# A change to a kernel

A Trainium2 kernel in raw Bass. Each change is traced through the code before it is run; then its result is given, and at the end why.

## The inputs

From the reference program:

~~~python
D_MODEL = 1024
BATCH = 1
SEQ = 128
DEPTH = 2
DEC_BATCH = 1
DEC_SEQ = 512
PAST_LEN = 128
GRID_W = 64
N_HEADS = 16
N_KV_HEADS = 4
HEAD_DIM = D_MODEL // N_HEADS
AXIS_DIM = HEAD_DIM // 2
ROPE_THETA = 10000.0
Q_BLOCK = 128
N_ATTN_LAYERS = (DEPTH + 1) // 2
N_CONV_LAYERS = DEPTH // 2
CONV_W = 3
PEER_HEADS = 8
N_KEYS = 128
N_EXPERTS = N_KEYS * N_KEYS
D_KEY = 256
D_KEY_HALF = D_KEY // 2
PEER_TOPK = 16
TOK_BLOCK = 128
N_MOD = 6
EPS = 1e-6
kernel_name = "hybrid_dit_gqa_shortconv_peer_step"
_drawn_inputs = setup_inputs
def setup_inputs(seed: int = 0) -> dict:
    key = jax.random.key(seed)
    ks = jax.random.split(key, 24)
    f32 = jnp.float32
    D = D_MODEL
    nrm = lambda k, shape, s: jax.random.normal(k, shape, f32) * s
    qkv_cols = (N_HEADS + 2 * N_KV_HEADS) * HEAD_DIM
    return {
        "x_prompt": nrm(ks[0], (BATCH, SEQ, D), 1.0),
        "x_sample": nrm(ks[1], (DEC_BATCH, DEC_SEQ, D), 1.0),
        "cache_k": nrm(ks[2], (DEC_BATCH, N_ATTN_LAYERS, PAST_LEN, N_KV_HEADS, HEAD_DIM), 1.0),
        "cache_v": nrm(ks[3], (DEC_BATCH, N_ATTN_LAYERS, PAST_LEN, N_KV_HEADS, HEAD_DIM), 1.0),
        "c": nrm(ks[4], (DEC_BATCH, D), 1.0),
        "c_ctx": nrm(ks[5], (D,), 1.0),
        "w_ada": nrm(ks[6], (DEPTH, D, N_MOD * D), 0.5 * D ** -0.5),
        "b_ada": nrm(ks[7], (DEPTH, N_MOD * D), 0.02),
        "norm_mix": 1.0 + nrm(ks[8], (DEPTH, D), 0.02),
        "norm_ffn": 1.0 + nrm(ks[9], (DEPTH, D), 0.02),
        "norm_final": 1.0 + nrm(ks[10], (D,), 0.02),
        "w_qkv": nrm(ks[11], (N_ATTN_LAYERS, D, qkv_cols), D ** -0.5),
        "q_gain": 1.0 + nrm(ks[12], (N_ATTN_LAYERS, HEAD_DIM), 0.02),
        "k_gain": 1.0 + nrm(ks[13], (N_ATTN_LAYERS, HEAD_DIM), 0.02),
        "w_o": nrm(ks[14], (N_ATTN_LAYERS, N_HEADS * HEAD_DIM, D), (N_HEADS * HEAD_DIM) ** -0.5),
        "w_bcx": nrm(ks[15], (N_CONV_LAYERS, D, 3 * D), D ** -0.5),
        "conv_w": nrm(ks[16], (N_CONV_LAYERS, CONV_W, D), CONV_W ** -0.5),
        "conv_b": nrm(ks[17], (N_CONV_LAYERS, D), 0.02),
        "w_conv_out": nrm(ks[18], (N_CONV_LAYERS, D, D), D ** -0.5),
        "w_pq": nrm(ks[19], (DEPTH, D, PEER_HEADS * D_KEY), D ** -0.5),
        "sub_keys": nrm(ks[20], (DEPTH, PEER_HEADS, 2, N_KEYS, D_KEY_HALF), D_KEY_HALF ** -0.5),
        "u_exp": nrm(ks[21], (DEPTH, N_EXPERTS, D), D ** -0.5),
        "v_exp": nrm(ks[22], (DEPTH, N_EXPERTS, D), PEER_HEADS ** -0.5),
    }
def setup_inputs(seed=0):
    import zlib
    import numpy as np
    out = dict(_drawn_inputs(seed))
    spreads = {}
    factors = {'cache_k': 5.233,
     'cache_v': 4.45,
     'norm_mix': 2.99,
     'norm_ffn': 4.348,
     'norm_final': 8.329,
     'q_gain': 8.0,
     'k_gain': 2.833,
     'conv_b': 27.588}
    for name, (base, spread) in spreads.items():
        noise = np.random.default_rng([zlib.crc32(name.encode()), seed]).standard_normal(out[name].shape)
        drawn = base * np.exp(spread * noise) if base else spread * noise
        out[name] = __import__('jax').numpy.asarray(drawn.astype(out[name].dtype))
    for name, factor in factors.items():
        out[name] = (out[name] * factor).astype(out[name].dtype)
    return out
~~~

## The kernel

This version passes the check below. Parts that the changes do not touch are left out, as marked.

~~~python
import math
import numpy as np
import concourse.bass as bass
from concourse import mybir
P = 128
ALU = mybir.AluOpType
ACT = mybir.ActivationFunctionType
F32 = mybir.dt.float32
F32R = mybir.dt.float32r
U32 = mybir.dt.uint32
AX_X = mybir.AxisListType.X
D = 1024
DJ = D // P
NS = 512
NP = 128
NT = NS + NP
TT = NT // P
DEPTH = 2
HEADS, KVH, HD = 16, 4, 64
GRID_W = 64
PH, NKEY, TOPK = 8, 128, 16
HC = PH * 2
# ... lines 23 to 25 left out
RAW = 4
NB_E = NKEY
TG = 16
GROUP = 8
N_ADA, N_QKV, N_WO, N_PQ, N_BCX, N_CO = 48, 12, 8, 16, 24, 8
STREAM = [("ada", N_ADA), ("qkv", N_QKV), ("wo", N_WO), ("pq", N_PQ), ("ada1", N_ADA), ("dense0", 2 * NB_E),
          ("bcx", N_BCX), ("co", N_CO), ("pq1", N_PQ), ("dense1", 2 * NB_E)]
RAW_AT, SPLIT_AT, PROJ_AT = {}, {}, {}
_raw = _split = _proj = 0
for _name, _n in STREAM:
    RAW_AT[_name], SPLIT_AT[_name], PROJ_AT[_name] = _raw, _split, _proj
# ... lines 37 to 41 left out
OH_BLOCKS = 16
LEAD, BETWEEN = (12, 20), 12
SEG = [[LEAD[l] + t * (OH_BLOCKS + BETWEEN) for t in range(TT - 1)] for l in range(DEPTH)]
OH_AT = [{SEG[l][t] + j: t * OH_BLOCKS + j for t in range(TT - 1) for j in range(OH_BLOCKS)} for l in range(DEPTH)]
# ... lines 46 to 48 left out
    at = []
# ... lines 50 to 59 left out
C_MEAN, C_HEAD, C_SWAP, C_ID, C_IOTA, C_COS, C_SIN, C_SEL = 0, 128, 256, 384, 512, 640, 1152, 1664
C_ALL = 1672
def hybrid_step(nc, xT, cond, consts, wstream, bada, gains, hgain, convp, kcache, vcache, subk,
                u_exp, v_exp, u_blocks, v_blocks, g_dram, ge_dram, x_dram, yT, k_new, v_new):
    off = [16512]
    def sb(name, shape, dt, at=None):
        size = int(np.prod(shape[1:])) * 4
        if at is None:
            at = off[0]
            off[0] += size
        return nc.alloc_sbuf_tensor_at(name, shape, dt, offset=at), at
    X, at_X = sb("X", [P, DJ, NT], F32)
    H, at_H = sb("H", [P, DJ, NT], F32)
    HH, at_HH = sb("HH", [P, DJ, NT], F32R)
    HL, _ = sb("HL", [P, DJ, NT], F32R)
    BIG, at_BIG = sb("BIG", [P, HC, NT], F32)
    RW, _ = sb("RW", [P, RAW, DJ, P], F32)
    SH, _ = sb("SH", [P, 2, DJ, P], F32R)
    SL, _ = sb("SL", [P, 2, DJ, P], F32R)
    SK, _ = sb("SK", [P, HC, NKEY], F32)
    CO, _ = sb("CO", [P, C_ALL], F32)
    CAND, at_CAND = sb("CAND", [P, PH, TOPK, TOPK], F32)
    WK, at_WK = sb("WK", [P, HC, NKEY], F32)
    HTOK, _ = sb("HTOK", [P, D], F32)
    ACC, _ = sb("ACC", [P, D], F32)
    small, _ = sb("small", [P, 768], F32)
    at_small = [off[0] - 3072]
    def tiny(name, n, dt=F32, shape=None):
        t, _ = sb(name, shape or [P, n], dt, at=at_small[0])
        at_small[0] += 32 * -(-n // 8)
        return t
    CS = tiny("CS", 16, shape=[P, DJ, 2])
    M = tiny("M", 192, shape=[P, DEPTH, N_ADA, 2])
    GS = tiny("GS", 64, shape=[P, DEPTH, 2, DJ, 2])
    BA = tiny("BA", 96, shape=[P, DEPTH, N_ADA])
    GN = tiny("GN", 40, shape=[P, 5, DJ])
    HG = tiny("HG", 10)
    CV = tiny("CV", 32, shape=[P, DJ, 4])
    EP = tiny("EP", 1)
    MX = tiny("MX", 2)
    NB = tiny("NB", 2)
# ... lines 101 to 106 stand in the diff
    IF, _ = sb("IF", [P, HC, TOPK], F32)
    TS, _ = sb("TS", [P, PH, TOPK], F32)
    PO, _ = sb("PO", [P, PH, TOPK], U32)
    AB, _ = sb("AB", [P, 2, PICKS], U32)
    ABF, _ = sb("ABF", [P, 2, PICKS], F32)
    I12, _ = sb("I12", [P, 2, PICKS], F32)
    EI, _ = sb("EI", [P, PICKS], U32)
    G, _ = sb("G", [P, PH, TOPK], F32)
    AA, _ = sb("AA", [P, PICKS], F32)
    WW, _ = sb("WW", [P, PICKS], F32)
    MR, _ = sb("MR", [P, 2, 2 * P], F32)
    CS4, _ = sb("CS4", [P, DJ, 32], F32)
    QB, _ = sb("QB", [P, 2, NT], F32, at=at_CAND)
# ... lines 120 to 126 stand in the diff
    GB = [sb(f"GB{k}", [P, NS // TG, GROUP, TG], F32, at=at)[0] for k, at in enumerate((at_BIG + 16384, at_HH))]
    GL, _ = sb("GL", [P, 4, NS], F32, at=at_BIG + 32768)
    WH, _ = sb("WH", [P, 4, NS], F32R, at=at_CAND)
    WL, _ = sb("WL", [P, 4, NS], F32R, at=at_WK)
    SQ, _ = sb("SQ", [P, 2, NT], F32, at=at_H)
    RN, _ = sb("RN", [P, 2, NT], F32, at=at_H + 2 * NT * 4)
    TR, _ = sb("TR", [P, 2, NS], F32, at=at_H + 4 * NT * 4)
    PR = [sb(f"PR{k}", [P, 2, NT], F32, at=at_H + at * NT * 4)[0] for k, at in enumerate((1, 5))]
# ... lines 135 to 140 stand in the diff
    RR, _ = sb("RR", [P, NT], F32, at=at_CAND + 2560)
    PS = nc.alloc_psum_tensor("PS", [P, 8, 512], F32)
    PSf = PS[:].rearrange("p b n -> p (b n)")
# ... lines 144 to 150 stand in the diff
        return ap.rearrange("p (b n) -> p b n", b=2)
    PIECES = ((NS, NT, 0), (0, NT // 2, 1), (NT // 2, NS, 1))
    MEAN, HEADM, SWAP, ID = (CO[:, c:c + P] for c in (C_MEAN, C_HEAD, C_SWAP, C_ID))
    IOTA = CO[:, C_IOTA:C_IOTA + NKEY]
# ... lines 155 to 157 left out
    sem = nc.alloc_semaphore
    x_in, small_in, const_in, cache_in = sem("x_in"), sem("small_in"), sem("const_in"), sem("cache_in")
    sk_in = sem("sk_in")
    raw_in = [sem(f"raw_in{k}") for k in range(RAW)]
    raw_used = sem("raw_used")
    hi_done = sem("hi_done")
    proj_done = sem("proj_done")
    evac_done = sem("evac_done")
    eps_done, cs_done, mod_done = sem("eps_done"), sem("cs_done"), sem("mod_done")
    row_copied, row_turned = sem("row_copied"), sem("row_turned")
    sq_done, var_done, rt_done, xn_done = sem("sq_done"), sem("var_done"), sem("rt_done"), sem("xn_done")
    h_done, hl_done = sem("h_done"), sem("hl_done")
    hsq_done, hvar_done, hrt_done, hq_done, hrot_done, hrope_done = (
        sem(n) for n in ("hsq_done", "hvar_done", "hrt_done", "hq_done", "hrot_done", "hrope_done"))
    score_done, nb_done, exp_done, p_done, pt_done, ptc_done, pv_done, o_done = (
# ... lines 173 to 179 stand in the diff
    sm_in, sm_out = sem("sm_in"), sem("sm_out")
# ... lines 181 to 184 left out
    a_done, g_done, acc_done, yt_done, peer_done = (
# ... lines 186 to 192 stand in the diff
    gb_in = [sem(f"gb_in{k}") for k in range(2)]
# ... lines 194 to 200 left out
    v_prod = sem("v_prod")
    v_acc = sem("v_acc")
    NORMS = [("mod", 0), ("peer", 0), ("mod", 1), ("peer", 1), ("final", 0)]
    UNITS = [(c, qt) for c in range(DJ) for qt in range(TT)]
# ... lines 205 to 219 stand in the diff
    def _(sp):
# ... lines 221 to 225 left out
        sp.dma_start(CV[:], convp).then_inc(small_in, 16)
        sp.dma_start(X[:], xT).then_inc(x_in, 16)
# ... lines 228 to 239 left out
        def experts(l):
# ... lines 241 to 300 left out
    def _(pool):
# ... lines 302 to 308 left out
        def experts(l):
            s0 = SPLIT_AT[f"dense{l}"]
            def low(r):
                if r < 2 * NB_E:
                    pool.wait_ge(hi_done, s0 + r + 1)
                    nc.gpsimd.tensor_tensor(SL[:, r % 2], RW[:, r % RAW], SH[:, r % 2].bitcast(F32),
                                            ALU.subtract).then_inc(raw_used, 1)
            def gather(table, first, p):
                n = l * 2 * PICKS + first + p
                pool.wait_ge(row_used, n + 1)
                pool.sem_inc(rows_asked)
                nc.gpsimd.indirect_dma_start(
                    ROWS[:, n % RING], None, table[l],
                    bass.IndirectOffsetOnAxis(ap=EI[:, p:p + 1], axis=0)).then_inc(row_in[n % RING], 16)
            low(0)
            for n in range(NB_E):
                low(n + 1)
                if n + 1 == PICK_AT[l][0]:
                    pool.wait_ge(ei_done, l + 1)
                for p in range(PICKS):
                    if PICK_AT[l][p] == n + 1:
                        gather(u_exp, 0, p)
            for n in range(NB_E):
                low(NB_E + n + 1)
                for p in range(PICKS):
                    if VPICK_AT[p] == n + 1:
                        gather(v_exp, PICKS, p)
# ... lines 336 to 342 left out
    def _(pe):
        mm = nc.tensor.matmul
        def modulation(name, first=0, end=N_ADA):
            g0 = RAW_AT[name] // RAW
            n0 = N_ADA // 2 * int(name == "ada1")
            def rows(i, h):
                for k in (2 * h, 2 * h + 1):
                    pe.wait_ge(raw_in[k], i * 16 + 16 * (g0 + 1))
                pe.wait_ge(row_copied, i * 2 + (n0 + h + 1))
                for j in range(DJ):
                    g = j % 4
                    last = mm(PSf[32 * g:32 * g + 32, 2560 + h * 1024:2816 + h * 1024].rearrange(
                        "p (k n) -> p k n", k=2), CS4[:, j], RW[:, 2 * h:2 * h + 2, j], start=(j < 4), stop=(j >= 4))
                last.then_inc(raw_used, 2)
            def turn(i, h):
                pe.wait_ge(row_copied, i * 2 + (n0 + h + 3))
                for k in range(2):
                    last = mm(PSf[:, bass.ds(i * (2 * RAW) + (6 * 512 + 4 * h + 2 * k), 2)],
                              MR[:, h, k * P:(k + 1) * P], SEL, start=True, stop=True)
                last.then_inc(row_turned, 1)
            i0, i1 = first // RAW, end // RAW
            rows(i0, 0)
            rows(i0, 1)
            turn(i0, 0)
            with pe.Fori(i0 + 1, i1) as i:
                rows(i, 0)
                turn(i - 1, 1)
# ... lines 370 to 414 stand in the diff
                pe.wait_ge(hrt_done, c)
            for b in range(2):
                last = mm(PS[:, 4 + b, 0:NT // 2], HEADM, SQ[:, c % 2, b * (NT // 2):(b + 1) * (NT // 2)],
                          start=True, stop=True)
            last.then_inc(hvar_done, 1)
        def swap_axes(c):
            pe.wait_ge(hq_done, c + 1)
# ... lines 422 to 434 stand in the diff
            c, qt = UNITS[n]
            if n > 0:
                pe.wait_ge(exp_done, 2 * n)
            keys = [(0, BIG[:, 8 + c // 4, 0:NS]), (NS, KC[:, c // 4])] if qt < 4 else [(0, BIG[:, 8 + c // 4, NS:NT])]
# ... lines 439 to 454 left out
        def values(n):
# ... lines 456 to 460 left out
            for kt in range(k):
                for half in range(2):
# ... lines 463 to 465 left out
                    elif kt < 4:
                        val = BIG[:, 10 + m, kt * P + a:kt * P + b]
                    else:
                        val = VC[:, m * P + a:m * P + b]
                    last = mm(PSf[a:b, 3584:3584 + P], val, PT[:, half, kt * P:(kt + 1) * P],
# ... lines 471 to 476 stand in the diff
            if n > 0:
                values(n - 1)
            turn(n, 0)
# ... lines 480 to 486 stand in the diff
                par = k % 2
                pe.wait_ge(evac_done, 2 + PROJ_AT[name] + k + 1)
                pe.wait_ge(sc_done, 2 + l * HC + k - 1)
                for slot, t in enumerate(SLOT_TILE):
# ... lines 491 to 506 stand in the diff
            last.then_inc(ht_ps, 1)
            if l == 0:
                pe.wait_ge(sc_done, 2 + HC)
                modulation("ada1", 0, N_ADA)
# ... lines 511 to 519 left out
            def quad(g):
                n, par = l * (NS // 4) + g, g % 2
                pe.wait_ge(oh_ready, n + 1)
# ... lines 523 to 529 stand in the diff
                pe.wait_ge(gelu_done, l * NB_E + n + 1)
                for j in range(DJ):
                    for q, (w, a) in enumerate(((SH, HH), (SH, HL), (SL, HH))):
                        last = mm(PS[:, n % 2], w[:, n % 2, j], a[:, j, 0:NS],
                                  start=(j == 0 and q == 0), stop=(j == DJ - 1 and q == 2))
                last.then_inc(a_prod, 1)
            def v_products(i):
                for k in range(4):
                    pe.wait_ge(raw_used, i * 4 + (r0 + NB_E + k + 1))
# ... lines 539 to 556 left out
            with pe.Fori(1, NB_E // 4 - 1) as i:
# ... lines 558 to 596 stand in the diff
                act.wait_ge(mod_done, 2)
            for j in range(DJ):
                act.wait_ge(xn_done, n * DJ + j + 1)
                if n == 4:
                    nc.scalar.activation(H[:, j], H[:, j], ACT.Copy, scale=GN[:, 4, j:j + 1]).then_inc(y_done, 1)
                    continue
                f = n % 2
                for s, (a, b) in enumerate(((NS, NT), (0, NS))):
                    nc.scalar.activation(H[:, j, a:b], H[:, j, a:b], ACT.Identity,
                                         scale=GS[:, n // 2, f, j, s:s + 1],
                                         bias=M[:, n // 2, 3 * f * DJ + j, s:s + 1])
                act.drain()
                nc.scalar.copy(HH[:, j], H[:, j]).then_inc(h_done, 1)
        def copy_rows(name, first=0, end=N_ADA):
            n0 = N_ADA // 2 * int(name == "ada1")
            with act.Fori(first // RAW, end // RAW) as i:
                for h in range(2):
                    act.wait_ge(raw_used, i * RAW + (RAW_AT[name] + 2 * h + 2))
                    act.wait_ge(row_turned, i * 2 + (n0 + h + 1))
                    nc.scalar.copy(MR[:, h], PSf[:, 2560 + h * 1024:2816 + h * 1024]).then_inc(row_copied, 1)
        act.sem_inc(row_copied, 2)
        act.wait_ge(eps_done, 1)
# ... lines 619 to 628 stand in the diff
        act.dma_start(VC[:], vcache).then_inc(cache_in, 16)
        def head_squares(c):
            act.wait_ge(evac_done, 2 + c + 1)
            if c > 1:
                act.wait_ge(hvar_done, c - 1)
            nc.scalar.square(SQ[:, c % 2], BIG[:, c]).then_inc(hsq_done, 1)
        def head_roots(c):
            act.wait_ge(hvar_done, c + 1)
# ... lines 637 to 650 stand in the diff
        def out_high(n):
            c, qt = UNITS[n]
            act.wait_ge(pv_done, n + 1)
            nc.scalar.copy(HH[:, c, qt * P:(qt + 1) * P], PSf[:, 3584:3584 + P]).then_inc(o_done, 1)
# ... lines 655 to 674 left out
                turned(n - 1)
# ... lines 676 to 690 stand in the diff
                scores_out(k)
            act.wait_ge(ht_ps, l + 1)
            nc.scalar.copy(HTOK[:], PSf[:, 1024:2048]).then_inc(ht_done, 1)
# ... lines 694 to 697 left out
            def high(r):
                act.wait_ge(raw_in[r % RAW], 16 * (g0 + r // RAW + 1))
# ... lines 700 to 706 left out
            def gelu(n):
# ... lines 708 to 710 left out
                nc.scalar.activation(GE[:, n % 4], PS[:, n % 2], ACT.Gelu_apprx_tanh).then_inc(gelu_done, 1)
            def layout(g):
# ... lines 713 to 717 left out
                    act.wait_ge(gw_done[tg % 2], 16 * (tg // 2))
# ... lines 719 to 724 stand in the diff
            def picks_out(t):
                act.wait_ge(pick_ps, l * 4 + t + 1)
                nc.scalar.copy(PK[:, t % 2].rearrange("p q t -> p (q t)"), PSf[:, 1024:1024 + 3 * P]).then_inc(pick_done, 1)
            def w_high(n):
                if n < NB_E:
                    act.wait_ge(w_done, l * NB_E + n + 1)
                    if n >= 4:
                        act.wait_ge(v_prod, l * NB_E + n - 3)
                    nc.scalar.copy(WH[:, n % 4], GL[:, n % 4]).then_inc(wh_done, 1)
            high(0)
            for n in range(NB_E):
# ... lines 736 to 739 left out
                    gelu(n - 1)
# ... lines 741 to 746 stand in the diff
                    w_high(n - (NB_E - 2))
            gelu(NB_E - 1)
            for n in range(NB_E):
# ... lines 750 to 752 left out
                if n == 0:
# ... lines 754 to 767 stand in the diff
        act.wait_ge(out_done, 48)
    @block.vector
    def _(dve):
        v = nc.vector
        def modulation(l):
            name = "ada1" if l else "ada"
            dve.wait_ge(row_turned, 2 + N_ADA // 2 * (l + 1))
            v.tensor_tensor(M[:, l], PSf[:, 3072:3072 + 96].rearrange("p (c s) -> p c s", s=2),
                            BA[:, l].unsqueeze(2).to_broadcast([P, N_ADA, 2]), ALU.add)
            dve.drain()
            for f in range(2):
                last = v.scalar_tensor_tensor(GS[:, l, f], M[:, l, (3 * f + 1) * DJ:(3 * f + 2) * DJ], 1.0,
                                              GN[:, 2 * l + f].unsqueeze(2).to_broadcast([P, DJ, 2]), ALU.add, ALU.mult)
            last.then_inc(mod_done, 1)
        def norm(n):
# ... lines 783 to 805 stand in the diff
                if k > 1:
                    dve.wait_ge(sc_ps, l * HC + k - 1)
                v.tensor_copy(halves(QB[:, k % 2]), ps_halves(k % 2)).then_inc(evac_done, 1)
        def gate_scalar(i, k, l, s):
            return M[:, l].rearrange("p c s -> p (c s)")[:, bass.ds(i * (2 * RAW) + (2 * 2 * DJ + 2 * k + s), 1)]
        def residual_out(name, n):
            with dve.Fori(0, n // RAW) as i:
                for k in range(RAW):
                    dve.wait_ge(proj_done, i * RAW + (PROJ_AT[name] + k + 3))
# ... lines 815 to 843 left out
        def route(n, picks_before):
# ... lines 845 to 866 left out
            if n % TT == 1:
                v.scalar_tensor_tensor(EI[:], I12[:, 0], float(NKEY), I12[:, 1], ALU.mult, ALU.add).then_inc(ei_done, 1)
            dve.wait_ge(sm_out, n + 1)
            v.tensor_reduce(Z[:], G[:], AX_X, ALU.add)
            dve.drain()
            v.reciprocal(Z[:], Z[:])
            dve.drain()
            v.tensor_tensor(G[:], G[:], Z[:].unsqueeze(2).to_broadcast([P, PH, TOPK]), ALU.mult)
        def experts(l):
# ... lines 876 to 887 stand in the diff
                n = l * 2 * PICKS + p
                wait_row(n)
                v.tensor_tensor_reduce(ROWS[:, n % RING], ROWS[:, n % RING], HTOK[:], 1.0, 0.0, ALU.mult, ALU.add,
# ... lines 891 to 953 left out
            dve.drain().then_inc(acc_done, 1)
            dve.wait_ge(v_prod, (l + 1) * NB_E)
            dve.wait_ge(x_back, 16 * (l + 1))
            for dj in range(DJ):
                x = X[:, dj, 0:NS]
                v.scalar_tensor_tensor(x, PS[:, dj], M[:, l, 5 * DJ + dj, 1:2], x, ALU.mult, ALU.add).then_inc(v_acc, 1)
# ... lines 960 to 966 stand in the diff
        dve.sem_inc(row_used, RING)
# ... lines 968 to 971 left out
        dve.drain()
# ... lines 973 to 979 stand in the diff
            v.tensor_tensor(BIG[:, c, 0:NS], BIG[:, c, 0:NS], COS, ALU.mult)
            dve.drain()
            v.tensor_tensor(BIG[:, c, 0:NS], BIG[:, c, 0:NS], TR[:, c % 2], ALU.add).then_inc(hrope_done, 1)
        def head_scale(c):
            dve.wait_ge(hrt_done, c + 1)
            v.reciprocal(RN[:, c % 2], RN[:, c % 2])
            dve.drain()
            v.scalar_tensor_tensor(BIG[:, c], BIG[:, c], HG[:, c:c + 1], RN[:, c % 2],
# ... lines 988 to 1002 stand in the diff
            at = slice(qt * P, (qt + 1) * P)
            v.tensor_tensor(HL[:, c, at], PSf[:, 3584:3584 + P], HH[:, c, at].bitcast(F32),
                            ALU.subtract).then_inc(oh_done, 1)
# ... lines 1006 to 1023 left out
        dve.drain().then_inc(act_lo, 1)
        residual_out("wo", N_WO)
        norm(1)
        dve.wait_ge(out_done, 32)
# ... lines 1028 to 1063 stand in the diff
        experts(1)
        norm(4)
# ... lines 1066 to 1084 left out
def kernel(x_prompt, x_sample, cache_k, cache_v, c, c_ctx, w_ada, b_ada, norm_mix, norm_ffn, norm_final,
# ... lines 1086 to 1094 left out
    wo = a["w_o"][0].reshape(HEADS, HD, D)[heads].reshape(D, D)
    bcx = cols(a["w_bcx"][0]).reshape(3, DJ, P, DJ, P)
    bcx = bcx[[1, 2, 0]].transpose(1, 0, 2, 3, 4).reshape(N_BCX, P, DJ, P)
# ... lines 1098 to 1136 left out
~~~

## The check

Each version is built for the chip and then run in the instruction-level simulator with its race detector on. The run must end, and the outputs must be finite and agree with the reference within bounds. A version can fail by a data race, a semaphore race, a deadlock, NaN or inf, wrong values, a read of memory that it has not written, or a refusal by the build. The simulator fills memory that was never written with NaN and refuses most reads of bytes that still belong to an earlier tile. The race detector takes semaphore waits and drains, with what follows from them, as order. Queue order serves between TensorE's matmuls and transposes, except in the row-tile case below; on another engine it does not order a compute instruction's write after an earlier compute instruction's read, whatever the distance. It also counts as data races, when nothing orders them, two engines on one PSUM bank and 32-partition quadrant, reads included; two matmuls from different row tiles of one tiling mode into one bank and quadrant; and two Pool instructions in which different Q7 cores both read or both write the same 16 partitions, the cores being counted from each operand's start partition. A wait on an engine's compute instruction covers its earlier compute instructions. Most reads of SBUF or PSUM bytes last written under another tensor's name are refused, padding included.

## Change 1, to the kernel above

~~~diff
--- before.py
+++ after.py
@@ -101,6 +101,7 @@
     RS = tiny("RS", 2)
     RI = tiny("RI", 2)
     Z = tiny("Z", 8)
+    TW = tiny("TW", 1)
     assert at_small[0] <= off[0]
     V16, _ = sb("V16", [P, HC, TOPK], F32)
     I16, _ = sb("I16", [P, HC, TOPK], U32)
@@ -120,7 +121,7 @@
     SC, _ = sb("SC", [P, TT, HC, NKEY], F32, at=at_BIG)
     ROWS, _ = sb("ROWS", [P, RING, D], F32, at=at_BIG)
     GT, _ = sb("GT", [P, 2, NKEY, TG], F32, at=at_X)
-    OH, _ = sb("OH", [P, 2, 4, 2, P], F32, at=at_H)
+    OH, _ = sb("OH", [P, 2, 2, 4, P], F32, at=at_H)
     PK, _ = sb("PK", [P, 2, 3, P], F32, at=at_H + 8192)
     GE, _ = sb("GE", [P, 4, NS], F32, at=at_H + 8192 + 3072)
     EQ, _ = sb("EQ", [P, PICKS, TOPK], F32, at=at_WK)
@@ -135,6 +136,9 @@
     PT, _ = sb("PT", [P, 2, NT], F32, at=at_H + 3 * NT * 4)
     KC, _ = sb("KC", [P, 2, P], F32, at=at_CAND)
     VC, _ = sb("VC", [P, 2 * P], F32, at=at_CAND + 1024)
+    SQR, _ = sb("SQR", [P, 3, NT], F32, at=at_WK)
+    HH2, _ = sb("HH2", [P, DJ, NT], F32R, at=at_BIG + DJ * NT * 4)
+    HL2, _ = sb("HL2", [P, DJ, NT], F32R, at=at_H)
     GC, _ = sb("GC", [P, NT], F32, at=at_WK)
     UU, _ = sb("UU", [P, NT], F32, at=at_WK + 2560)
     CC, _ = sb("CC", [P, NT], F32, at=at_CAND)
@@ -144,7 +148,7 @@
     def ps_pair(par):
         return PSf[:, par * 1024:par * 1024 + NT]
     def at_var(n):
-        return 2048 if n else 0
+        return 2048 if n % 2 else 0
     def ps_halves(par):
         return PS[:, 2 * par:2 * par + 2, 0:NT // 2]
     def halves(ap):
@@ -173,7 +177,8 @@
         sem(n) for n in ("score_done", "nb_done", "exp_done", "p_done", "pt_done",
                          "ptc_done", "pv_done", "o_done"))
     oh_done = sem("oh_done")
-    act_hi, act_lo = sem("act_hi"), sem("act_lo")
+    act_lo, conv_hi, conv_lo = sem("act_lo"), sem("conv_hi"), sem("conv_lo")
+    vt_ps, vt_done = sem("vt_ps"), sem("vt_done")
     sc_ps, sc_done = sem("sc_ps"), sem("sc_done")
     x_saved, x_back = sem("x_saved"), sem("x_back")
     ht_ps, ht_done = sem("ht_ps"), sem("ht_done")
@@ -186,7 +191,7 @@
         sem(n) for n in ("a_done", "g_done", "acc_done", "yt_done", "peer_done"))
     y_done, out_done = sem("y_done"), sem("out_done")
     pick_ready, pick_ps, pick_done = sem("pick_ready"), sem("pick_ps"), sem("pick_done")
-    oh_ready = sem("oh_ready")
+    oh_eq, oh_ready = sem("oh_eq"), sem("oh_ready")
     gq_done = sem("gq_done")
     gt_done = sem("gt_done")
     gw_done = [sem(f"gw_done{k}") for k in range(2)]
@@ -205,15 +210,9 @@
     def key_tiles(n):
         return 5 if UNITS[n][1] < 4 else 1
     TURNED = [sum(3 if key_tiles(b) > 1 else 2 for b in range(n + 1)) for n in range(len(UNITS))]
-    def wait_x(eng, n):
-        if n == 0:
-            eng.wait_ge(x_in, 16)
-        elif n in (1, 3):
-            last = PROJ_AT["pq"] if n == 1 else PROJ_AT["pq1"]
-            eng.wait_ge(evac_done, 2 + last)
-        else:
-            eng.wait_ge(peer_done, n // 2)
-            eng.wait_ge(v_acc, (n // 2) * DJ)
+    NORM_STEPS = [0]
+    for _n in range(5):
+        NORM_STEPS.append(NORM_STEPS[-1] + DJ + int(_n in (2, 4)))
     block_cm = nc.Block()
     block = block_cm.__enter__()
     @block.sync
@@ -370,45 +369,61 @@
                 rows(i, 1)
                 turn(i, 0)
             turn(i1 - 1, 1)
-        def variance(n):
+        def variance(n, j):
+            pe.wait_ge(sq_done, NORM_STEPS[n] + j + 1)
+            at, sq = at_var(n), SQR[:, j % 3]
+            last = mm(PSf[:, at:at + NS], MEAN, sq[:, 0:NS], start=(j == 0), stop=(j == DJ - 1))
+            if n not in (2, 4):
+                last = mm(PSf[:, at + NS:at + NT], MEAN, sq[:, NS:NT], start=(j == 0), stop=(j == DJ - 1))
+            last.then_inc(var_done, 1)
+        def variance_prompt(n):
+            pe.wait_ge(sq_done, NORM_STEPS[n + 1])
             for j in range(DJ):
-                pe.wait_ge(sq_done, n * DJ + j + 1)
-                mm(PSf[:, at_var(n):at_var(n) + NS], MEAN, H[:, j, 0:NS], start=(j == 0), stop=(j == DJ - 1))
-                last = mm(PSf[:, at_var(n) + NS:at_var(n) + NT], MEAN, H[:, j, NS:NT], start=(j == 0), stop=(j == DJ - 1))
+                last = mm(PSf[:, NS:NT], MEAN, H[:, j, NS:NT], start=(j == 0), stop=(j == DJ - 1))
             last.then_inc(var_done, 1)
-        def chunk_product(k):
+        def chunk_product(k, hi=HH, lo=HL):
             for j in range(DJ):
-                for n, (w, a) in enumerate(((SH, HH), (SH, HL), (SL, HH))):
+                for n, (w, a) in enumerate(((SH, hi), (SH, lo), (SL, hi))):
                     st, sp_ = (j == 0 and n == 0), (j == DJ - 1 and n == 2)
                     for b in range(2):
                         last = mm(PS[:, 2 * (k % 2) + b, 0:NT // 2], w[:, k % 2, j],
                                   a[:, j, b * (NT // 2):(b + 1) * (NT // 2)], start=st, stop=sp_)
             return last
-        def chunk_product_tokens(k):
-            for t in range(TT):
-                for j in range(DJ):
-                    for n, (w, a) in enumerate(((SH, HH), (SH, HL), (SL, HH))):
-                        last = mm(PSf[:, (k % 2) * 1024 + t * P:(k % 2) * 1024 + (t + 1) * P],
-                                  a[:, j, t * P:(t + 1) * P], w[:, k % 2, j],
-                                  start=(j == 0 and n == 0), stop=(j == DJ - 1 and n == 2))
-            return last
+        def first_products(name, ready, base, hi=HH, lo=HL):
+            for k in range(2):
+                wait_chunk(PROJ_AT[name], RAW_AT[name], k)
+            for j in range(DJ):
+                pe.wait_ge(ready, base + j + 1)
+                for k in range(2):
+                    for n, (w, a) in enumerate(((SH, hi), (SH, lo), (SL, hi))):
+                        st, sp_ = (j == 0 and n == 0), (j == DJ - 1 and n == 2)
+                        for b in range(2):
+                            last = mm(PS[:, 2 * k + b, 0:NT // 2], w[:, k, j],
+                                      a[:, j, b * (NT // 2):(b + 1) * (NT // 2)], start=st, stop=sp_)
+                    if j == DJ - 1:
+                        last.then_inc(proj_done, 1)
         def wait_chunk(s, raw, k):
             pe.wait_ge(raw_used, raw + k + 1)
             pe.wait_ge(evac_done, s + k + 1)
-        def project(name, n):
-            with pe.Fori(0, n // RAW) as i:
-                for k in range(RAW):
-                    wait_chunk(i * RAW + PROJ_AT[name], i * RAW + RAW_AT[name], k)
-                    chunk_product(k).then_inc(proj_done, 1)
+        def project(name, first, n, hi=HH, lo=HL, norm=None):
+            for k in range(first, n):
+                wait_chunk(PROJ_AT[name], RAW_AT[name], k)
+                chunk_product(k, hi, lo).then_inc(proj_done, 1)
+                if norm is not None and k >= 2:
+                    variance(norm, k - 2)
+            if norm is not None:
+                variance(norm, DJ - 2)
+                variance(norm, DJ - 1)
         pe.sem_inc(proj_done, 2)
         pe.sem_inc(gq_done, 2)
         pe.sem_inc(row_turned, 2)
         pe.wait_ge(const_in, 16)
         pe.wait_ge(cs_done, 1)
         modulation("ada", 0, 8)
-        variance(0)
+        for j in range(DJ):
+            variance(0, j)
         modulation("ada", 8, N_ADA)
-        pe.wait_ge(hl_done, DJ)
+        first_products("qkv", hl_done, 0)
         def head_mean(c):
             pe.wait_ge(hsq_done, c + 1)
             if c > 0:
@@ -422,13 +437,22 @@
             if c > 1:
                 pe.wait_ge(hrope_done, c - 1)
             mm(PS[:, 6 + c % 2], SWAP, BIG[:, c, 0:NS], start=True, stop=True).then_inc(hrot_done, 1)
-        for k in range(N_QKV):
-            wait_chunk(PROJ_AT["qkv"], RAW_AT["qkv"], k)
-            (chunk_product if k < 10 else chunk_product_tokens)(k).then_inc(proj_done, 1)
-            if 1 <= k < 11:
+        def turn_values(m):
+            pe.wait_ge(evac_done, 2 + 10 + m + 1)
+            for t in range(TT):
+                last = nc.tensor.transpose(PSf[:, m * 1024 + t * P:m * 1024 + (t + 1) * P],
+                                           BIG[:, 12 + m, t * P:(t + 1) * P], ID)
+            last.then_inc(vt_ps, 1)
+        for k in range(1, N_QKV):
+            if k > 1:
+                wait_chunk(PROJ_AT["qkv"], RAW_AT["qkv"], k)
+                chunk_product(k).then_inc(proj_done, 1)
+            if k < 11:
                 head_mean(k - 1)
             if k >= 2:
                 swap_axes(k - 2)
+        turn_values(0)
+        turn_values(1)
         pe.wait_ge(hrope_done, 10)
         pe.wait_ge(cache_in, 32)
         def scores(n):
@@ -471,6 +495,7 @@
                               start=(kt == 0), stop=(kt == k - 1))
             last.then_inc(pv_done, 1)
         scores(0)
+        pe.wait_ge(vt_done, 2)
         for n in range(len(UNITS)):
             if n + 1 < len(UNITS):
                 scores(n + 1)
@@ -480,7 +505,7 @@
             turn(n, 1)
         values(len(UNITS) - 1)
         pe.wait_ge(act_lo, 1)
-        project("wo", N_WO)
+        project("wo", 0, N_WO, norm=1)
         def project_scores(l, name):
             pe.wait_ge(sk_in, 16 * (l + 1))
             def scores_of(k):
@@ -491,16 +516,14 @@
                     at = 2048 + par * 1024 + slot * P
                     last = mm(PSf[:, at:at + P], QB[:, par, t * P:(t + 1) * P], SK[:, k], start=True, stop=True)
                 last.then_inc(sc_ps, 1)
-            for k in range(N_PQ):
-                pe.wait_ge(raw_used, RAW_AT[name] + k + 1)
-                pe.wait_ge(evac_done, PROJ_AT[name] + k + 1)
+            first_products(name, hl_done, DJ * (2 * l + 1))
+            scores_of(0)
+            for k in range(2, N_PQ):
+                wait_chunk(PROJ_AT[name], RAW_AT[name], k)
                 chunk_product(k).then_inc(proj_done, 1)
-                if k > 0:
-                    scores_of(k - 1)
+                scores_of(k - 1)
             scores_of(N_PQ - 1)
         def experts(l, name):
-            variance(2 * l + 1)
-            pe.wait_ge(hl_done, DJ * (2 * l + 2))
             project_scores(l, name)
             for j in range(DJ):
                 last = nc.tensor.transpose(PSf[:, 1024 + j * P:1024 + (j + 1) * P], H[:, j, NS:NT], ID)
@@ -523,7 +546,7 @@
                 pe.wait_ge(gt_done, n + 1)
                 for q in range(4):
                     at = 3072 + par * 512 + q * P
-                    last = mm(PSf[:, at:at + P], OH[:, par, q, 0], OH[:, par, q, 1], start=True, stop=True)
+                    last = mm(PSf[:, at:at + P], OH[:, par, 0, q], OH[:, par, 1, q], start=True, stop=True)
                 last.then_inc(gq_done, 1)
             def u_product(n):
                 pe.wait_ge(raw_used, r0 + n + 1)
@@ -558,39 +581,58 @@
                 v_products(i)
             v_products(NB_E // 4 - 1)
             pe.wait_ge(acc_done, l + 1)
-            pe.wait_ge(v_acc, l * DJ + 2)
+            pe.wait_ge(v_acc, l * DJ + 4)
             for j in range(DJ):
-                last = nc.tensor.transpose(PSf[:, j * P:(j + 1) * P], ACC[:, j * P:(j + 1) * P], ID)
+                last = nc.tensor.transpose(PSf[:, 1024 + j * P:1024 + (j + 1) * P], ACC[:, j * P:(j + 1) * P], ID)
             last.then_inc(yt_done, 1)
+            for j in range(DJ):
+                variance(2 * l + 2, j)
+            variance_prompt(2 * l + 2)
         experts(0, "pq")
-        variance(2)
-        pe.wait_ge(hl_done, 3 * DJ)
-        project("bcx", N_BCX)
-        pe.wait_ge(act_lo, 2)
-        project("co", N_CO)
+        first_products("bcx", hl_done, 2 * DJ)
+        project("bcx", 2, N_BCX)
+        first_products("co", conv_lo, 0, HH2, HL2)
+        project("co", 2, N_CO, HH2, HL2, norm=3)
         experts(1, "pq1")
-        variance(4)
     @block.scalar
     def _(act):
         def split_high(name, g, k, s):
             act.wait_ge(raw_in[k], g * 16 + 16)
             act.wait_ge(proj_done, s + 1)
             nc.scalar.copy(SH[:, k % 2], RW[:, k]).then_inc(hi_done, 1)
-        def split_all(name, n):
-            with act.Fori(0, n // RAW) as i:
-                for k in range(RAW):
-                    split_high(name, i + RAW_AT[name] // RAW, k, i * RAW + (PROJ_AT[name] + k))
-        def squares(n):
-            wait_x(act, n)
-            for j in range(DJ):
-                nc.scalar.square(H[:, j], X[:, j]).then_inc(sq_done, 1)
+        def split_chunk(name, k):
+            split_high(name, RAW_AT[name] // RAW + k // RAW, k % RAW, PROJ_AT[name] + k)
+        def square(n, j):
+            if j > 2:
+                act.wait_ge(var_done, NORM_STEPS[n] + j - 2)
+            if n == 0:
+                act.wait_ge(x_in, 16)
+            elif n in (1, 3):
+                act.wait_ge(evac_done, 2 + PROJ_AT["wo" if n == 1 else "co"] + j + 1)
+            else:
+                act.wait_ge(v_acc, (n // 2 - 1) * DJ + j + 1)
+            w = NS if n in (2, 4) else NT
+            nc.scalar.square(SQR[:, j % 3, 0:w], X[:, j, 0:w]).then_inc(sq_done, 1)
+        def square_prompt(n):
+            act.wait_ge(peer_done, n // 2)
+            nc.scalar.square(H[:, :, NS:NT], X[:, :, NS:NT]).then_inc(sq_done, 1)
+        def load_root():
+            nc.scalar.activation(TW[:], EP[:], ACT.Sqrt)
         def root(n):
-            act.wait_ge(var_done, n + 1)
+            act.wait_ge(var_done, NORM_STEPS[n + 1])
             nc.scalar.activation(RR[:], PSf[:, at_var(n):at_var(n) + NT], ACT.Sqrt, bias=EP[:]).then_inc(rt_done, 1)
+        def residual(name, norm, following):
+            for k in range(2 if name == "co" else 0, DJ):
+                split_chunk(name, k)
+                if k >= 2:
+                    square(norm, k - 2)
+            load_root()
+            split_chunk(following, 0)
+            square(norm, DJ - 2)
+            split_chunk(following, 1)
+            square(norm, DJ - 1)
+            root(norm)
         def norm(n):
-            if n > 0:
-                squares(n)
-                root(n)
             if n == 0:
                 act.wait_ge(mod_done, 1)
             if n == 2:
@@ -619,10 +661,13 @@
         act.wait_ge(small_in, 16 * 5)
         nc.scalar.activation(CS4[:, :, 0:2], CS[:], ACT.Silu).then_inc(cs_done, 1)
         act.dma_start(SK[:], subk[0]).then_inc(sk_in, 16)
-        squares(0)
+        for j in range(DJ):
+            square(0, j)
         copy_rows("ada", 0, 8)
         root(0)
         copy_rows("ada", 8, N_ADA)
+        split_chunk("qkv", 0)
+        split_chunk("qkv", 1)
         norm(0)
         act.wait_ge(hl_done, DJ)
         act.dma_start(KC[:], kcache).then_inc(cache_in, 16)
@@ -637,14 +682,14 @@
             if c > 1:
                 act.wait_ge(hq_done, c - 1)
             nc.scalar.activation(halves(RN[:, c % 2]), ps_halves(2), ACT.Sqrt, bias=EP[:]).then_inc(hrt_done, 1)
-        for k in range(N_QKV):
-            split_high("qkv", RAW_AT["qkv"] // RAW + k // RAW, k % RAW, PROJ_AT["qkv"] + k)
+        for k in range(2, N_QKV):
+            split_chunk("qkv", k)
             if 3 <= k < 13:
                 head_roots(k - 3)
             if 2 <= k < 12:
                 head_squares(k - 2)
         head_roots(9)
-        act.wait_ge(evac_done, 2 + N_QKV)
+        act.wait_ge(vt_done, 2)
         act.dma_start(v_new, BIG[:, 10:12, NS:NT]).then_inc(out_done, 16)
         act.wait_ge(hrope_done, 10)
         act.dma_start(k_new, BIG[:, 8:10, NS:NT]).then_inc(out_done, 16)
@@ -676,15 +721,15 @@
         out_high(len(UNITS) - 2)
         turned(len(UNITS) - 1)
         out_high(len(UNITS) - 1)
-        split_all("wo", N_WO)
+        residual("wo", 1, "pq")
         def experts(l, name):
             norm(2 * l + 1)
             def scores_out(k):
                 act.wait_ge(sc_ps, l * HC + k + 1)
                 at = 2048 + (k % 2) * 1024
                 nc.scalar.copy(SC[:, :, k], PSf[:, at:at + NT].rearrange("p (s n) -> p s n", n=NKEY)).then_inc(sc_done, 1)
-            for k in range(N_PQ):
-                split_high(name, RAW_AT[name] // RAW + k // RAW, k % RAW, PROJ_AT[name] + k)
+            for k in range(2, N_PQ):
+                split_chunk(name, k)
                 if k > 2:
                     scores_out(k - 3)
             for k in range(N_PQ - 3, N_PQ):
@@ -719,6 +764,12 @@
                 out = GT[:, tg % 2, :, (g % 4) * 4:(g % 4) * 4 + 4].rearrange("p i t -> p t i")
                 at = 3072 + (g % 2) * 512
                 nc.scalar.copy(out, PSf[:, at:at + 512].rearrange("p (t i) -> p t i", t=4)).then_inc(gt_done, 1)
+            def gates(g):
+                act.wait_ge(oh_eq, l * (NS // 4) + g + 1)
+                for q in range(4):
+                    t, oh = (g % 32) * 4 + q, OH[:, g % 2, 1, q]
+                    last = nc.scalar.activation(oh, oh, ACT.Copy, scale=PK[:, (g // 32) % 2, 2, t:t + 1])
+                last.then_inc(oh_ready, 1)
             def softmax(slot):
                 act.wait_ge(sm_in, l * TT + slot + 1)
                 nc.scalar.activation(G[:], G[:], ACT.Exp).then_inc(sm_out, 1)
@@ -741,6 +792,9 @@
                 if n - 1 in OH_AT[l]:
                     layout(2 * OH_AT[l][n - 1])
                     layout(2 * OH_AT[l][n - 1] + 1)
+                if n in OH_AT[l]:
+                    gates(2 * OH_AT[l][n])
+                    gates(2 * OH_AT[l][n] + 1)
                 if n in EXP_AT[l]:
                     softmax(EXP_AT[l][n])
                 if n >= NB_E - 2:
@@ -754,14 +808,32 @@
                     act.wait_ge(a_done, l + 1)
                     nc.scalar.activation(AA[:], AA[:], ACT.Gelu_apprx_tanh).then_inc(g_done, 1)
         experts(0, "pq")
+        act.wait_ge(v_prod, NB_E)
+        split_chunk("bcx", 0)
+        split_chunk("bcx", 1)
+        for j in range(DJ):
+            square(2, j)
+        load_root()
+        square_prompt(2)
+        root(2)
         norm(2)
-        split_all("bcx", N_BCX)
-        act.wait_ge(evac_done, 2 + PROJ_AT["co"])
+        def conv_high(j):
+            act.wait_ge(evac_done, 2 + PROJ_AT["bcx"] + 3 * j + 3)
+            nc.scalar.copy(HH2[:, j], BIG[:, j]).then_inc(conv_hi, 1)
+        for q in range(2, N_BCX):
+            split_chunk("bcx", q)
+            if q % 3 == 1 and q > 1:
+                conv_high(q // 3 - 1)
+        split_chunk("co", 0)
+        split_chunk("co", 1)
+        conv_high(DJ - 1)
+        residual("co", 3, "pq1")
+        experts(1, "pq1")
         for j in range(DJ):
-            last = nc.scalar.copy(HH[:, j], BIG[:, j])
-        last.then_inc(act_hi, 1)
-        split_all("co", N_CO)
-        experts(1, "pq1")
+            square(4, j)
+        load_root()
+        square_prompt(4)
+        root(4)
         norm(4)
         act.wait_ge(y_done, DJ)
         act.dma_start(yT, H[:]).then_inc(out_done, 16)
@@ -783,23 +855,22 @@
             dve.wait_ge(rt_done, n + 1)
             v.reciprocal(RR[:], RR[:])
             dve.drain()
-            for j in range(DJ):
+            def scaled(j):
                 v.tensor_tensor(H[:, j], X[:, j], RR[:], ALU.mult).then_inc(xn_done, 1)
+            def low(j):
+                dve.wait_ge(h_done, n * DJ + j + 1)
+                v.tensor_tensor(HL[:, j], H[:, j], HH[:, j].bitcast(F32), ALU.subtract).then_inc(hl_done, 1)
+            first = DJ if n in (0, 4) else 2
+            for j in range(first):
+                scaled(j)
             if n == 4:
                 return
+            if n == 0:
+                modulation(0)
             for j in range(DJ):
-                dve.wait_ge(h_done, (n if n < 4 else 0) * DJ + j + 1)
-                v.tensor_tensor(HL[:, j], H[:, j], HH[:, j].bitcast(F32), ALU.subtract).then_inc(hl_done, 1)
-        def norm_first():
-            dve.wait_ge(rt_done, 1)
-            v.reciprocal(RR[:], RR[:])
-            dve.drain()
-            for j in range(DJ):
-                v.tensor_tensor(H[:, j], X[:, j], RR[:], ALU.mult).then_inc(xn_done, 1)
-            modulation(0)
-            for j in range(DJ):
-                dve.wait_ge(h_done, j + 1)
-                v.tensor_tensor(HL[:, j], H[:, j], HH[:, j].bitcast(F32), ALU.subtract).then_inc(hl_done, 1)
+                if j + first < DJ:
+                    scaled(j + first)
+                low(j)
         def queries_out(l, name):
             for k in range(N_PQ):
                 dve.wait_ge(proj_done, PROJ_AT[name] + k + 3)
@@ -876,12 +947,10 @@
             def one_hots(g):
                 n, par, pk = l * (NS // 4) + g, g % 2, PK[:, (g // 32) % 2]
                 dve.wait_ge(gq_done, n + 1)
-                for q in range(4):
-                    t = (g % 32) * 4 + q
-                    v.tensor_scalar(OH[:, par, q, 0], IOTA, pk[:, 0, t:t + 1], None, ALU.is_equal)
-                    last = v.tensor_scalar(OH[:, par, q, 1], IOTA, pk[:, 1, t:t + 1], pk[:, 2, t:t + 1],
-                                           ALU.is_equal, ALU.mult)
-                last.then_inc(oh_ready, 1)
+                t = (g % 32) * 4
+                shape = [P, 2, 4, P]
+                v.tensor_tensor(OH[:, par], IOTA.unsqueeze(1).unsqueeze(1).to_broadcast(shape),
+                                pk[:, 0:2, t:t + 4].unsqueeze(3).to_broadcast(shape), ALU.is_equal).then_inc(oh_eq, 1)
             def wait_row(n):
                 dve.wait_ge(row_in[n % RING], 16 * (n // RING + 1))
             def u_pick(p):
@@ -960,7 +1029,7 @@
             dve.wait_ge(yt_done, l + 1)
             for j in range(DJ):
                 x = X[:, j, NS:NT]
-                last = v.scalar_tensor_tensor(x, PSf[:, j * P:(j + 1) * P],
+                last = v.scalar_tensor_tensor(x, PSf[:, 1024 + j * P:1024 + (j + 1) * P],
                                               M[:, l, 5 * DJ + j, 0:1], x, ALU.mult, ALU.add)
             last.then_inc(peer_done, 1)
         dve.sem_inc(evac_done, 2)
@@ -973,7 +1042,7 @@
         v.memset(EP[:], EPS).then_inc(eps_done, 1)
         dve.wait_ge(small_in, 16 * 5)
         v.tensor_scalar(HG[:, 0:8], HG[:, 0:8], HD ** -0.5, None, ALU.mult)
-        norm_first()
+        norm(0)
         def head_rope(c):
             dve.wait_ge(hrot_done, c + 1)
             v.tensor_tensor(TR[:, c % 2], PS[:, 6 + c % 2], SIN, ALU.mult)
@@ -988,15 +1057,16 @@
                                    ALU.mult, ALU.mult).then_inc(hq_done, 1)
         for k in range(N_QKV):
             dve.wait_ge(proj_done, PROJ_AT["qkv"] + k + 3)
-            if k < 10:
-                v.tensor_copy(halves(BIG[:, k]), ps_halves(k % 2)).then_inc(evac_done, 1)
-            else:
-                v.tensor_copy(BIG[:, k], ps_pair(k % 2)).then_inc(evac_done, 1)
+            to = k if k < 10 else k + 2
+            v.tensor_copy(halves(BIG[:, to]), ps_halves(k % 2)).then_inc(evac_done, 1)
             if k >= 3:
                 head_rope(k - 3)
             if 1 <= k < 11:
                 head_scale(k - 1)
         head_rope(9)
+        for m in range(2):
+            dve.wait_ge(vt_ps, m + 1)
+            v.tensor_copy(BIG[:, 10 + m], ps_pair(m)).then_inc(vt_done, 1)
         def out_low(n):
             c, qt = UNITS[n]
             dve.wait_ge(o_done, n + 1)
@@ -1028,36 +1098,33 @@
         queries_out(0, "pq")
         experts(0)
         norm(2)
-        with dve.Fori(0, 2) as i:
-            for q in range(12):
-                jl, part = q // 3, q % 3
-                dve.wait_ge(proj_done, i * 12 + (PROJ_AT["bcx"] + q + 3))
-                ps = ps_halves(q % 2)
-                cv = CV[:].rearrange("p j t -> p (j t)")
-                def tap(n):
-                    return cv[:, bass.ds(i * 16 + (jl * 4 + n), 1)]
-                if part == 0:
-                    v.tensor_copy(halves(GC[:]), ps).then_inc(evac_done, 1)
-                    dve.drain()
-                elif part == 1:
-                    v.tensor_tensor(halves(UU[:]), halves(GC[:]), ps, ALU.mult).then_inc(evac_done, 1)
-                    dve.drain()
-                    v.tensor_scalar(CC[:], UU[:], tap(1), tap(3), ALU.mult, ALU.add)
-                    dve.drain()
-                    for a, b in ((0, NS), (NS, NT)):
-                        v.scalar_tensor_tensor(CC[:, a + 1:b], UU[:, a:b - 1], tap(0), CC[:, a + 1:b], ALU.mult, ALU.add)
-                    dve.drain()
-                    for a, b in ((0, NS), (NS, NT)):
-                        v.scalar_tensor_tensor(CC[:, a:b - 1], UU[:, a + 1:b], tap(2), CC[:, a:b - 1], ALU.mult, ALU.add)
-                    dve.drain()
-                else:
-                    v.tensor_tensor(halves(BIG[:, bass.ds(i * 4 + jl, 1)].rearrange("p o n -> p (o n)")),
-                                    halves(CC[:]), ps, ALU.mult).then_inc(evac_done, 1)
-                    dve.drain()
-        dve.wait_ge(act_hi, 1)
-        for j in range(DJ):
-            last = v.tensor_tensor(HL[:, j], BIG[:, j], HH[:, j].bitcast(F32), ALU.subtract)
-        last.then_inc(act_lo, 1)
+        def conv_low(j):
+            dve.wait_ge(conv_hi, j + 1)
+            v.tensor_tensor(HL2[:, j], BIG[:, j], HH2[:, j].bitcast(F32), ALU.subtract).then_inc(conv_lo, 1)
+        for q in range(N_BCX):
+            j, part = q // 3, q % 3
+            dve.wait_ge(proj_done, PROJ_AT["bcx"] + q + 3)
+            ps = ps_halves(q % 2)
+            if part == 0:
+                v.tensor_copy(halves(GC[:]), ps).then_inc(evac_done, 1)
+                dve.drain()
+            elif part == 1:
+                v.tensor_tensor(halves(UU[:]), halves(GC[:]), ps, ALU.mult).then_inc(evac_done, 1)
+                dve.drain()
+                v.tensor_scalar(CC[:], UU[:], CV[:, j, 1:2], CV[:, j, 3:4], ALU.mult, ALU.add)
+                dve.drain()
+                for a, b in ((0, NS), (NS, NT)):
+                    v.scalar_tensor_tensor(CC[:, a + 1:b], UU[:, a:b - 1], CV[:, j, 0:1], CC[:, a + 1:b], ALU.mult, ALU.add)
+                dve.drain()
+                for a, b in ((0, NS), (NS, NT)):
+                    v.scalar_tensor_tensor(CC[:, a:b - 1], UU[:, a + 1:b], CV[:, j, 2:3], CC[:, a:b - 1], ALU.mult, ALU.add)
+                dve.drain()
+                if j > 0:
+                    conv_low(j - 1)
+            else:
+                v.tensor_tensor(halves(BIG[:, j]), halves(CC[:]), ps, ALU.mult).then_inc(evac_done, 1)
+                dve.drain()
+        conv_low(DJ - 1)
         residual_out("co", N_CO)
         norm(3)
         queries_out(1, "pq1")
~~~

### Trace

1. Hunks in order.
- `TW` is a new one-column scratch in `small`; `OH` is reshaped to [P,2,2,4,P].
- New overlays: `SQR` at at_WK (three slots), `HH2` at `BIG[:, 8:16]`, `HL2` at at_H.
- `at_var` now goes by parity. `act_hi` is dropped; `conv_hi`, `conv_lo`, `vt_ps`, `vt_done` and `oh_eq` are added. `wait_x` gives way to `NORM_STEPS`.
- PE: `variance(n, j)` reads `SQR`. Also new are `variance_prompt`, `first_products`, a `project` with interleaved variance, and `turn_values`. The ACC transposes move to banks 2-3.
- ACT: `square(n, j)` has a ring wait on `var_done`. `load_root`, `residual`, early splits, `gates` and `conv_high` are added.
- DVE: `norm` is interleaved, `one_hots` becomes one compare, the values are turned after projection, and the conv loop is unrolled with `conv_low`.

2. Space and shapes. In `small`, the tiny tiles take 64+768+256+384+160+64+128 = 1824 bytes, then EP, MX, NB, RS, RI, Z and TW at 32 each, giving 2048, under 3072. `SQR` takes 3·640·4 = 7680 of the 8192 bytes of `WK`. `HH2` takes 8·640·4 = 20480 bytes from at_BIG+20480, ending exactly at the 40960 bytes of `BIG`. `HL2` equals `H` in size. These close.

3. `NORM_STEPS`. The extra step belongs to norms 2 and 4: [0, 8, 16, 25, 33, 42]. PE increments `var_done` once per `variance` and once per `variance_prompt`, so `root(n)` waiting for `NORM_STEPS[n + 1]` matches. `sq_done` counts the same way.

4. First norm, ACT side. The stream runs `act.sem_inc(row_copied, 2)`, the `eps_done` and `small_in` waits, Silu with `cs_done`, then `for j in range(DJ): square(0, j)`, and only then `copy_rows("ada", 0, 8)`. Inside `square` stands `if j > 2: act.wait_ge(var_done, NORM_STEPS[n] + j - 2)`.
- j=0, 1, 2: no ring wait, only `x_in` ≥ 16. Slots 0, 1, 2 are written and `sq_done` reaches 3.
- j=3: slot 0 again, wait `var_done` ≥ 0+3-2 = 1.
- j=7: wait `var_done` ≥ 5.
The wait itself is right for a three-slot ring. Question: can PE reach `variance(0, 0)` while ACT stands at j=3?

5. First norm, PE side. After `pe.wait_ge(const_in, 16)` and `pe.wait_ge(cs_done, 1)`, the order is `modulation("ada", 0, 8)` and then `variance(0, j)`. With first=0, end=8 and RAW=4, i0=0, i1=2, and n0=0 because the name is "ada".
- `rows(0, 0)`: wait `row_copied` ≥ 1. The initial increment gives 2, so it passes.
- `rows(0, 1)`: wait `row_copied` ≥ 2, passes.
- `turn(0, 0)`: `pe.wait_ge(row_copied, i * 2 + (n0 + h + 3))` = 3. The value is 2.
The third increment must come from the copy of the h=0 rows into `MR[:, 0]`, which `turn` reads.

6. Who can supply it? `row_copied` is incremented by the initial `act.sem_inc(row_copied, 2)` and by `nc.scalar.copy(MR[:, h], ...)` in `copy_rows`. That first call follows all eight `square(0, j)` in ACT's program, and ACT is held at j=3. The only `var_done` increments are in `variance` and `variance_prompt`, both on PE and both behind `modulation("ada", 0, 8)`. `pe.sem_inc` primes `proj_done`, `gq_done` and `row_turned`, not `var_done`.
The cycle is ACT at `square(0, 3)` for `var_done` 1; PE at `turn(0, 0)` for `row_copied` 3; and `row_copied` 3 behind ACT's `square(0, 7)`. In the old order the squares wrote eight separate columns of `H` without waiting for PE, so ACT always reached the copies.
The Trainium skill's page on debugging hangs names an unsatisfiable set of semaphore waits as a usual cause; this is one. A wait holds its engine's stream, and nothing lets ACT pass on to a later copy.

7. Does anything else stop it earlier? The work before the cycle is input DMAs, VectorE's memsets and `HG` scaling, Silu, three squares into `SQR` and the row matmuls. `SQR` slots 0-2 are written once and first read by PE after `sq_done`. The row matmuls write banks 5 and 7. No conflict appears.

8. Build legality of the new operands. `one_hots` uses three free dims with SBUF inputs on VectorE, a legal form. `gates` scales `OH` by a [P,1] operand on ScalarE. `turn_values` writes 128-column pieces, each inside one bank. `load_root` reads `EP` after `eps_done`. No refusal is visible.

9. Residual norms. In `residual("wo", 1, "pq")`, ACT at k=5 runs `split_chunk` and then `square(1, 3)`, needing `var_done` ≥ 9. PE issues `variance(1, 0)` after product 2, already split, so it is reachable. At the end `split_chunk("pq", 1)` needs all eight wo products; PE issues product 7 before `variance(1, 6)`. No cycle there. Banks 4-5 are apart from the products' banks 0-3.

10. Norm 2. PE waits `v_acc` ≥ 4, so banks 0-3 are evacuated before the ACC transposes into banks 2-3. `variance(2, j)` uses bank 0 and the prompt sum bank 1, while DVE reads banks 2-7. `square(2, 3)` waits for `variance(2, 0)`, which PE reaches once `acc_done` and `v_acc` come from DVE. Neither depends on a later ACT instruction, so no cycle.

11. Conv. `conv_high(0)` follows `split_chunk("bcx", 4)`, which needs product 2 only. DVE asks for `conv_hi` 1 after chunk 4's evacuation, and PE can finish chunk 4 without it. The last, `conv_high(7)`, needs evacuation of chunk 23 and DVE supplies it before `conv_low(7)`. `HL2` overwrites `H` after `conv_hi`, a wait that reaches back past the readers of `H`. This part holds.

12. Weighing. The later parts traced hold, but the first norm contains a cycle independent of timing: three squares can run ahead, the fourth needs a variance matmul queued behind a turn that needs a row copy queued behind the eighth square. It is met at the start of the run, before any output. The forecast is a hang.

Verdict before the run: it deadlocks (chance of passing: 2 in 100).

### Result

The version deadlocked.

~~~text
DeadlockException: Deadlock detected!
simulate(): machine quiescent with 15 timeline(s) still parked — deadlock:
  Core 0: ACT waits for PE, PE waits for ACT.
  The program has branches, so an instruction said to be still to come may never run.
  Core 0: ACT is stuck at I-21525 (EventSemaphore, just before kernel.py:615): var_done (Sem119) is 0 and must be >= 1. PE I-6577 (Matmult, kernel.py:377) would add 1, but comes 31 instructions after I-6535, where PE is stuck; 41 more instructions would add to it.
  Core 0: PE is stuck at I-6535 (Matmult, kernel.py:359): row_copied (Sem116) is 2 and must be >= 3. ACT I-21554 (TensorCopy, kernel.py:658) would add 1, but comes 14 instructions after I-21525, where ACT is stuck; 5 more instructions would add to it.
  Core 0: PL is stuck at I-2779 (TensorTensor, kernel.py:306): hi_done (Sem110) is 0 and must be >= 1. ACT I-21593 (TensorCopy, kernel.py:602) would add 1, but comes 33 instructions after I-21525, where ACT is stuck; 595 more instructions would add to it.
  Core 0: DVE is stuck at I-27775 (Reciprocal, kernel.py:856): rt_done (Sem120) is 0 and must be >= 1. ACT I-21565 (Activation, kernel.py:623) would add 1, but comes 21
~~~

## Trying a fix

Step 6 found it: ACT lacks `var_done` 1, PE lacks `row_copied` 3. The variances must precede PE's first modulation, keeping the ring wait. Likely second slip: `scores(0)` writes banks 0-3 before `vt_done` 2 ends DVE's reads there, so that wait moves up.

~~~diff
--- before.py
+++ after.py
@@ -420,7 +420,7 @@
         pe.wait_ge(const_in, 16)
         pe.wait_ge(cs_done, 1)
-        modulation("ada", 0, 8)
         for j in range(DJ):
             variance(0, j)
+        modulation("ada", 0, 8)
         modulation("ada", 8, N_ADA)
         first_products("qkv", hl_done, 0)
@@ -495,6 +495,6 @@
                               start=(kt == 0), stop=(kt == k - 1))
             last.then_inc(pv_done, 1)
+        pe.wait_ge(vt_done, 2)
         scores(0)
-        pe.wait_ge(vt_done, 2)
         for n in range(len(UNITS)):
             if n + 1 < len(UNITS):
~~~

Each `variance(0, j)` now needs only `square(0, j)`, so ACT passes all eight squares and reaches the copies that PE's `turn` awaits. Banks 0-1 stay clear of the modulation's banks 5-7. The earlier `vt_done` wait asks DVE only for work that needs no scores, so it closes no cycle. The bank numbers of `scores` rest on left-out lines. The remaining risk is a race in the large rest of the change, which the deadlock kept from running. Chance of passing: 70 in 100.

The patched version passed the check.

The run confirms that the cycle is gone and that the rest, never reached before, passes; the patched version was not run on a chip. It cures the fault, keeping the ring, and gives up overlap of the first modulation with the squares. "must precede" is too strong: `copy_rows("ada", 0, 8)` could instead go before ACT's squares. The `vt_done` hunk, a guess at left-out lines, is not proven.

## Why change 1 failed

The deciding rule comes from the code: a wait in an engine's stream holds everything that follows it, so a ring's writer may wait for its reader only if nothing that the reader's engine does before the awaited release needs an instruction queued behind that wait. A chip would hang too: the Trainium skill's page on debugging hangs lists an unsatisfiable set of semaphore waits as a cause.

The trace in hindsight. The forecast of a hang was right. Step 6 decided it, on the counts of steps 4 and 5. The first run settled only the first-norm cycle. The patched version then ran the residual, norm 2 and conv parts of steps 9 to 11 and passed, which agrees with their findings. Step 10 rested on left-out lines for what leads to `acc_done`. The trace checked `turn_values` for bank bounds but did not ask whether `scores(0)`, issued before `pe.wait_ge(vt_done, 2)`, could overwrite banks that DVE still reads. The patched version moves that wait up, but no run tested the old place: the target lines of `scores` are left out, so this stays a likely second fault.

To carry over. When separate buffers become a short ring with a wait on the consumer, list what the consumer's engine does before each release, and check that none of it needs, directly or through another engine, an instruction queued after the producer's wait for that release.
